# A change to a kernel

A Trainium2 kernel in Tile. Each change is traced through the code before it is run; then its result is given, and at the end why.

## The inputs

From the reference program:

~~~python
D_MODEL = 1024
BATCH = 1
SEQ = 512
DEPTH = 1
RWKV_HEADS = 4
RWKV_HEAD_DIM = 64
RWKV_WIDTH = RWKV_HEADS * RWKV_HEAD_DIM
DECAY_LORA = 64
AAA_LORA = 64
GATE_LORA = 128
RWKV_LN_EPS = 64e-5
FOX_HEADS = 4
FOX_HEAD_DIM = 64
FOX_WIDTH = FOX_HEADS * FOX_HEAD_DIM
MLA_HEADS = 4
QK_NOPE_DIM = 128
QK_ROPE_DIM = 64
V_HEAD_DIM = 128
Q_LORA_RANK = 384
KV_LORA_RANK = 256
MLA_WIDTH = MLA_HEADS * V_HEAD_DIM
ROPE_THETA = 10000.0
N_BRANCHES = 3
D_FF = 4 * D_MODEL
Q_BLOCK = 128
NORM_EPS = 1e-6
MASK_VALUE = -1e30
RWKV_COLS = 3 * RWKV_WIDTH + DECAY_LORA + AAA_LORA + GATE_LORA
FOX_COLS = 3 * FOX_WIDTH + FOX_HEADS
MLA_COLS = Q_LORA_RANK + KV_LORA_RANK + QK_ROPE_DIM
GATE_COLS = N_BRANCHES * D_MODEL
IN_COLS = RWKV_COLS + FOX_COLS + MLA_COLS + GATE_COLS
kernel_name = 'hybrid_rwkv7_fox_mla_gated_decoder'
_first_inputs = setup_inputs
~~~

The reference program's inputs, by name, type and shape:

~~~text
x: float32 [1, 512, 1024]
c: float32 [1, 1024]
positions: int32 [1, 512]
w_in: float32 [1, 1024, 5572]
mu_shift: float32 [1, 1024]
w0: float32 [1, 256]
w_decay_up: float32 [1, 64, 256]
a0: float32 [1, 256]
w_aaa_up: float32 [1, 64, 256]
w_gate_up: float32 [1, 128, 256]
k_k: float32 [1, 256]
k_a: float32 [1, 256]
r_k: float32 [1, 4, 64]
ln_x_g: float32 [1, 256]
ln_x_b: float32 [1, 256]
b_forget: float32 [1, 4]
q_norm_g: float32 [1, 384]
w_q_up: float32 [1, 384, 768]
kv_norm_g: float32 [1, 256]
w_kv_up: float32 [1, 256, 1024]
w_branch_a: float32 [1, 256, 1024]
w_branch_b: float32 [1, 256, 1024]
w_branch_c: float32 [1, 512, 1024]
w_out: float32 [1, 1024, 1024]
w_mod: float32 [1, 1024, 6144]
b_mod: float32 [1, 6144]
norm_mix_pre: float32 [1, 1024]
norm_mix_post: float32 [1, 1024]
norm_ffn_pre: float32 [1, 1024]
norm_ffn_post: float32 [1, 1024]
w_ffn_up: float32 [1, 1024, 4096]
w_ffn_down: float32 [1, 4096, 1024]
~~~

## The kernel

This version passes the check below. Parts that the changes do not touch are left out, as marked.

~~~python
import math
from contextlib import ExitStack
import numpy as np
import concourse.bacc as bacc
import concourse.bass as bass
import concourse.tile as tile
from concourse import mybir
from concourse.bass_utils import run_bass_kernel_spmd
from concourse.masks import make_identity
F32 = mybir.dt.float32
F32R = mybir.dt.float32r
BF16 = mybir.dt.bfloat16
# ... lines 13 to 19 left out
P = 128
S = 512
NT = S // P
D = 1024
NB = D // P
# ... lines 25 to 28 left out
MLA_SCALE = 192 ** -0.5
# ... lines 30 to 32 left out
FFN_GROUPS = (13, 13, 6)
HALF_F = 6
HC = 16
WARM = 6
# ... lines 37 to 43 stand in the diff
def _layout(fields):
    at, spans = 0, {}
    for name, n in fields:
        spans[name] = (at, n)
# ... lines 48 to 59 left out
def _two_pi_parts():
    rest, parts = 2.0 * math.pi, []
    for _ in range(3):
# ... lines 63 to 66 left out
class Builder:
    def __init__(self, nc, tc, a, out, taps=None):
        self.nc, self.tc, self.a, self.out, self.taps = nc, tc, a, out, taps or {}
    def tap(self, name, ap):
        if name in self.taps:
            self.nc.sync.dma_start(self.taps[name], ap)
    def col(self, name, i=0, n=1):
        return self.cols[:, COLS[name][0] + i:COLS[name][0] + i + n]
    def cst(self, name):
        at, n = CST[name]
        return self.cstt[:, at:at + n]
    def sml(self, name, n=1):
        return self.sm.tile([P, n], F32, tag="sm", name=name)
    def hilo(self, hi, lo, src, scale=None):
        nc = self.nc
        if scale is None:
            nc.scalar.activation(hi, src, AF.Copy)
            nc.vector.tensor_tensor(lo, src, hi.bitcast(F32), ALU.subtract)
        else:
            nc.scalar.activation(hi, src, AF.Copy, scale=scale)
            nc.vector.scalar_tensor_tensor(lo, src, scale, hi.bitcast(F32), ALU.mult, ALU.subtract)
    def stream(self, src, piece, pool=None, step=None):
        nc, pool = self.nc, pool or self.wp
        total = src.shape[1]
        step = step or max(piece, (1024 // piece) * piece)
        for at in range(0, total, step):
            n = min(step, total - at)
            raw = self.wp.tile([P, n], F32, tag="wr", name="wraw", bufs=3)
            nc.sync.dma_start(raw, src[:, at:at + n])
            for b in range(0, n, piece):
                m = min(piece, n - b)
                hi = pool.tile([P, m], F32R, tag="wh", name="whi")
                lo = pool.tile([P, m], F32R, tag="wl", name="wlo")
                self.hilo(hi, lo, raw[:, b:b + m])
                yield hi, lo
# ... lines 102 to 104 left out
        mm(out, lhs[0], rhs[1], start=False, stop=False)
        mm(out, lhs[1], rhs[0], start=False, stop=stop)
    def block(self, ps, w, h, kbs, cols=slice(0, S), at=0):
        n = len(kbs)
# ... lines 109 to 129 stand in the diff
            enter = ctx.enter_context
            self.cp = enter(tc.tile_pool(name="cp", bufs=1))
            self.sm = enter(tc.tile_pool(name="sm", bufs=24))
            self.wp = enter(tc.tile_pool(name="wp", bufs=2))
# ... lines 134 to 139 left out
            self.ident = cp.tile([P, P], F32, name="ident")
            make_identity(nc, self.ident)
            self.ones = cp.tile([P, P], F32, name="ones")
            nc.vector.memset(self.ones, 1.0)
            self.eps = cp.tile([P, 1], F32, name="eps")
            nc.vector.memset(self.eps, EPS)
# ... lines 146 to 151 left out
    def conditioning(self, pool):
# ... lines 153 to 155 left out
        th = pool.tile([P, D], F32, name="th")
        nc.scalar.activation(th, self.crow, AF.Tanh, scale=0.5)
# ... lines 158 to 161 left out
        self.nc.vector.scalar_tensor_tensor(w, w, 0.5, self.crow, ALU.mult, ALU.mult, accum_out=dst)
    def mod_col_pool(self, dst, w):
        self.nc.gpsimd.tensor_tensor(w, w, self.crow, ALU.mult)
        self.nc.scalar.activation(w, w, AF.Copy, scale=0.5, accum_out=dst)
    def mod_stream(self):
        for n, (i, d) in enumerate((i, d) for i in (2, 3, 4, 5) for d in range(NB)):
# ... lines 168 to 174 stand in the diff
            yield
    def some_mods(self, n):
        for _ in range(n):
            next(self.modgen, None)
    def finish_mods(self):
        nc = self.nc
        for _ in self.modgen:
            pass
        for i, g in ((2, "gpost"), (5, "fpost")):
            nc.vector.tensor_tensor(self.mod[i], self.mod[i], self.col(f"b{i}", 0, NB), ALU.add)
            nc.vector.tensor_tensor(self.mod[i], self.mod[i], self.col(g, 0, NB), ALU.mult)
        b3 = self.sml("b3", NB)
        nc.vector.tensor_scalar(b3, self.col("b3", 0, NB), 1.0, None, ALU.add)
        nc.vector.tensor_tensor(self.mod[3], self.mod[3], b3, ALU.add)
        nc.vector.tensor_tensor(self.mod[3], self.mod[3], self.col("fpre", 0, NB), ALU.mult)
        nc.vector.tensor_tensor(self.mod[4], self.mod[4], self.col("b4", 0, NB), ALU.add)
        self.gain_rows = {}
        for i in (2, 5):
            ps = self.prw.tile([P, S], F32, tag="rw", name="prow")
            nc.tensor.transpose(ps[0:NB, 0:P], self.mod[i], self.ident)
# ... lines 195 to 198 left out
            self.gain_rows[i] = dst.rearrange("d p -> (d p)")[None, :].broadcast_to([P, D])
    def rope_tables(self, pool):
# ... lines 201 to 208 left out
        nc.vector.tensor_tensor(ang, posf[:, :, None].broadcast_to(shp),
                                self.col("invf", 0, 32)[:, None, :].broadcast_to(shp), ALU.mult)
# ... lines 211 to 222 left out
    def mixer(self):
        nc, tc, a = self.nc, self.tc, self.a
        right = lambda name, **kw: tc.tile_pool(name=name, bufs=1, side="right", reuse_waits="tile", **kw)
        psum = lambda name, bufs: tc.tile_pool(name=name, bufs=bufs, space=PSUM, reuse_waits="tile")
        with ExitStack() as yst:
            with ExitStack() as ps0:
                pz = ps0.enter_context(psum("pz", 7))
# ... lines 230 to 232 left out
                zps = self.startup(pz, pm)
# ... lines 234 to 238 left out
                self.attn_inputs(pz, zps)
            with ExitStack() as ps1:
# ... lines 241 to 247 left out
                with psum("pry", 5) as self.prw, right("bp") as self.bp:
# ... lines 249 to 252 left out
                    with tc.tile_pool(name="wa", bufs=2) as self.wap:
# ... lines 254 to 256 left out
    def fill(self, us):
        self.credit += us
        while self.credit > 0 and self.fillers and self.fillers[0][0] <= self.step:
            self.credit -= next(self.fillers[0][1], None) or self.drop()
        self.credit = min(self.credit, 0.0)
    def drop(self):
        self.fillers.pop(0)
        return 0.0
    def finish(self, steps):
        while any(s is steps for _, s in self.fillers):
            next(self.fillers[0][1], None) or self.drop()
    def pieces(self, jobs):
        for src, piece in jobs:
            yield from self.stream(src, piece)
# ... lines 271 to 273 left out
    def block_steps(self, ps, w, h, kbs, at=0):
        for i, kb in enumerate(kbs):
            sl = slice(at + i * P, at + (i + 1) * P)
            self.mm3(ps, (w[0][:, sl], w[1][:, sl]), (h[0][kb], h[1][kb]), i == 0, i == len(kbs) - 1)
            if i < len(kbs) - 1:
                yield MM3
    def acct(self):
        return self.acc.tile([P, S], F32, tag="acc", name="acc")
    def startup(self, pz, pm):
        nc, tc, a = self.nc, self.tc, self.a
        with tc.tile_pool(name="sp", bufs=1, side="right") as sp:
# ... lines 285 to 291 left out
            bc = pm.tile([P, S], F32, tag="m", name="bc")
            warm = sp.tile([P, S], F32, name="warm")
            nc.gpsimd.memset(warm, 0.0)
            for i in range(WARM):
                nc.tensor.matmul(bc, self.ones, warm, start=True, stop=True)
            ssum = sp.tile([P, S], F32, name="ssum")
            nc.scalar.activation(ssum, x[0], AF.Square)
            for d in range(1, NB):
                sq = sp.tile([P, S], F32, tag="sq", name="sq", bufs=2)
                nc.scalar.activation(sq, x[d], AF.Square)
# ... lines 302 to 308 stand in the diff
                wm = sp.tile([P, 2, D], F32, tag="wm", name="wm", bufs=3)
                nc.sync.dma_start(wm, a["wmod"][:, d, 0:2, :])
                if d == 2:
                    nc.sync.dma_start(self.cstt, a["cst"])
                raw = self.wp.tile([P, 896], F32, tag="wr", name="wraw", bufs=3)
# ... lines 314 to 318 left out
                nc.vector.scalar_tensor_tensor(A, acc[0], b1[:, d:d + 1], self.col("gpre", d), ALU.add, ALU.mult)
                nc.vector.tensor_tensor(B, acc[1], self.col("b1", d), ALU.add)
                t = sp.tile([P, S], F32, tag="ht", name="ht", bufs=2)
                nc.vector.scalar_tensor_tensor(t, x[d], A, bc, ALU.mult, ALU.mult)
                hi = self.hp.tile([P, S], F32R, tag="h", name=f"hh{d}")
                lo = self.hp.tile([P, S], F32R, tag="h", name=f"hl{d}")
                nc.scalar.activation(hi, t, AF.Identity, bias=B)
# ... lines 326 to 328 left out
                whi = self.wp.tile([P, 896], F32R, tag="wh", name="whi")
                wlo = self.wp.tile([P, 896], F32R, tag="wl", name="wlo")
                self.hilo(whi, wlo, raw)
                for i in range(7):
                    sl = slice(i * P, (i + 1) * P)
                    self.mm3(zps[i], (whi[:, sl], wlo[:, sl]), (hi, lo), d == 0, d == NB - 1)
            self.tap("hhi0", self.h[0][0].bitcast(F32))
        return zps
    def attn_inputs(self, pz, zps):
        nc, a, ap = self.nc, self.a, self.ap
        wk = lambda name: ap.tile([P, S], F32, tag="wk", name=name, bufs=5)
        self.wk = wk
        h = self.h
        lraw = [ap.tile([P, 3, S], F32, tag="pth", name="lraw", bufs=2) for _ in range(2)]
        lat = [lraw[i // 3][:, i % 3] for i in range(5)]
        for i in range(5):
            nc.scalar.activation(lat[i], zps[i], AF.Copy)
        self.qk = lambda name: ap.tile([P, S], F32R, tag="qk", name=name, bufs=12)
# ... lines 347 to 353 left out
        self.fv = [[self.vt(f"fv{q}{i}") for i in range(2)] for q in "hl"]
        self.kpe = ap.tile([P, NT, 64], F32, name="kpe")
        self.lf = ap.tile([P, NT, 4], F32, name="lf")
        pn = [pz.tile([P, NCG], F32, tag="z", name=f"n{t}") for t in range(NT)]
        self.lat = [None] * 5
        norms = [self.lat_norm(pz, lat, at, n, g) for at, n, g in ((0, 3, "qg"), (3, 2, "kvg"))]
        kb = 0
        for whi, wlo in self.stream(a["wn"], NCG):
            for t in range(NT):
                sl = slice(t * P, (t + 1) * P)
                self.mm3(pn[t], (h[0][kb][:, sl], h[1][kb][:, sl]), (whi, wlo), kb == 0, kb == NB - 1)
            kb += 1
            self.some_mods(MODS_N)
            if kb in (2, 3):
# ... lines 368 to 373 stand in the diff
        for t in range(NT):
            vl = slice((t % 2) * 256, (t % 2) * 256 + 256)
            self.hilo(self.fv[0][t // 2][:, vl], self.fv[1][t // 2][:, vl], pn[t][:, 0:256])
        self.log_forget()
        gen = self.stream(a["wz"][:, 0:2 * D], D)
        for i, (dst, name, sc) in enumerate(((self.fq, "fq1", 0.125), (self.fk, "fk1", None))):
            ps = pz.tile([P, S], F32, tag="z", name="zz")
            self.block(ps, next(gen), h, range(NB))
            if i == 0:
                self.feed = self.pieces(self.attn_weights())
# ... lines 384 to 395 stand in the diff
        s = wk("ssum")
        nc.scalar.activation(s, lat[at], AF.Square)
        for i in range(1, n):
# ... lines 399 to 410 stand in the diff
            hi = ap.tile([P, S], F32R, name=f"lath{at + i}")
            lo = ap.tile([P, S], F32R, name=f"latl{at + i}")
            self.hilo(hi, lo, t)
            self.lat[at + i] = (hi, lo)
    def log_forget(self):
        nc, wk = self.nc, self.wk
# ... lines 417 to 428 left out
        self.lfx = wk("lfx").rearrange("p (t g c) -> p t g c", t=NT, g=4)
        nc.gpsimd.memset(self.lfx, 0.0)
        nc.vector.tensor_copy(self.lfx[:, :, :, 0:4], self.lf[:, :, None, :].broadcast_to([P, NT, 4, 4]))
        self.cmaskr = self.cp.tile([P, P], F32R, name="cmaskr")
        nc.gpsimd.tensor_copy(self.cmaskr, self.cst("cmask"))
        self.identr = self.cp.tile([P, P], F32R, name="identr")
        nc.gpsimd.tensor_copy(self.identr, self.ident)
        self.cq = self.qk("cq")
        self.ck = wk("ck")
        nc.gpsimd.memset(self.ck, 1.0)
        nc.gpsimd.tensor_copy(self.cq, self.ck)
    def forget_cumsum(self, pz):
        nc, cq, ck = self.nc, self.cq, self.ck
        pc = pz.tile([P, S], F32, tag="z", name="pcum")
# ... lines 443 to 446 left out
        chi = self.wk("chi").bitcast(F32R)
# ... lines 448 to 451 left out
        nc.vector.tensor_tensor(ck[96:128], chi[96:128].bitcast(F32), pc[96:128], ALU.subtract)
    def attn_weights(self):
        a = self.a
        z = lambda i: (a["wz"][:, (2 + i) * D:(3 + i) * D], D)
        up = lambda i: (a["wqk"][:, i * 640:(i + 1) * 640], 640)
        bc = [x for d in range(NB) for x in ((a["wgb"][:, d, 0:2 * D], D), (a["wgb"][:, d, 2 * D:], 768))]
        return [z(0), z(1), z(2), (a["wqr"], 768), (a["wv"], D), up(0), z(3), up(1), z(4), up(2), z(5), up(3),
                z(6), z(7)] + bc
    def attention(self):
        nc = self.nc
        self.omu = self.cp.tile([P, 8], F32, name="omu")
        nc.vector.tensor_scalar(self.omu, self.col("mu", 0, 8), -1.0, 1.0, ALU.mult, ALU.add)
        z = [self.z_steps(i) for i in range(8)]
        prep = self.mla_prep()
        up = [self.mla_up(i) for i in range(4)]
        self.mq = [None] * 4
        self.fillers = [(0, z[0]), (0, z[1]), (0, z[2]), (0, prep), (12, up[0]), (0, z[3]), (16, up[1]), (0, z[4]),
                        (20, up[2]), (0, z[5]), (24, up[3]), (0, z[6]), (0, z[7])]
# ... lines 470 to 475 stand in the diff
            if hd < 8:
                if j == 0:
                    if hd >= 4:
                        self.finish(up[hd - 4])
                    state[hd] = self.head_start(heads[hd])
                self.softmax(state[hd], j)
                self.some_mods(MODS_A)
                if k == 22:
                    self.finish_mods()
            self.fill(FILL_A)
            hd, j = divmod(k - 1, NT)
            if 0 <= hd < 8:
                self.transposes(state[hd], j)
            hd, j = divmod(k - 2, NT)
            if hd >= 0 and j == NT - 1:
                self.attend(state[hd])
        self.finish(z[6])
    def head_start(self, head):
        ap = self.ap
        logits, scale, vof, dst, rows = head()
        pt = [ap.tile([P, 4 * PTS + P], F32R, tag="pt" + q, name="pt" + q, bufs=2) for q in "hl"]
        return dict(logits=logits, scale=scale, vof=vof, dst=dst, rows=rows, pt=pt, p=[None] * NT)
    def softmax(self, st, j):
        nc, n, scale = self.nc, (j + 1) * P, st["scale"]
        ps = self.psc.tile([P, S], F32, tag="sc", name="sc")
        st["logits"](j, ps[:, 0:n])
        nb, den, rden = self.sml("nb"), self.sml("den"), self.sml("rden")
        nc.vector.tensor_reduce(nb, ps[:, 0:n], AX.X, ALU.max, negate=True)
        if scale != 1.0:
            nc.vector.tensor_scalar(nb, nb, scale, None, ALU.mult)
        p = self.wk("p")
        nc.scalar.activation(p[:, 0:n], ps[:, 0:n], AF.Exp, bias=nb, scale=scale, accum_out=den)
# ... lines 508 to 510 left out
    def transposes(self, st, j):
        nc, p = self.nc, st["p"][j]
        tp = self.pat.tile([P, NT, P], F32, tag="tp", name="tp")
        for kb in range(j + 1):
            nc.tensor.transpose(tp[:, kb, :], p[:, kb * P:(kb + 1) * P], self.ident)
        at = j * P if j < 2 else (j + 1) * P - PTS
        off = slice(0, P) if j < 2 else slice(PTS - P, PTS)
# ... lines 518 to 520 left out
    def attend(self, st):
        pt = st["pt"]
        pv = self.pat.tile([P, S], F32, tag="pv", name="pv")
        for kb in range(NT):
            sl = slice(kb * PTS + kb * P, kb * PTS + S)
            self.mm3(pv[:, kb * P:], st["vof"](kb), (pt[0][:, sl], pt[1][:, sl]), kb == 0, kb == NT - 1)
# ... lines 527 to 531 left out
    def fox_head(self, hd):
        def start():
            nc, cq, ck, identr, cmaskr = self.nc, self.cq, self.ck, self.identr, self.cmaskr
            if hd == 0:
                self.next_y()
            rows = slice((hd % 2) * 64, (hd % 2) * 64 + 64)
            q, k = self.fq[hd // 2], self.fk[hd // 2]
            ckh = self.qk("ckh")
            nc.vector.tensor_scalar(ckh, ck, self.col("sel", hd), None, ALU.mult)
            def logits(j, ps):
                n, ql = (j + 1) * P, slice(j * P, (j + 1) * P)
                self.mm3(ps, (q[0][rows, ql], q[1][rows, ql]), (k[0][rows, 0:n], k[1][rows, 0:n]), True, False)
                nc.tensor.matmul(ps, cq[:, ql], ckh[:, 0:n], start=False, stop=False)
                nc.tensor.matmul(ps[:, j * P:n], identr, cmaskr, start=False, stop=True)
            half = slice((hd // 2) * P, (hd // 2) * P + P)
            vof = lambda kb: tuple(f[kb // 2][:, (kb % 2) * 256:][:, half] for f in self.fv)
            return logits, 1.0, vof, hd // 2, rows
        return start
    def mla_prep(self):
        nc, a, ap, wk = self.nc, self.a, self.ap, self.wk
        def rope(src, t, nh, dst):
            c = self.cos[:, t, None, None, :].broadcast_to([P, nh, 2, 32])
            s = self.sin[:, t, None, None, :].broadcast_to([P, nh, 2, 32])
            tt = wk("rope").rearrange("p (x h two f) -> p x h two f", x=2, h=4, two=2)
            t1, t2 = tt[:, 0, 0:nh], tt[:, 1, 0:nh]
            v = src.rearrange("p (h two f) -> p h two f", h=nh, two=2)
            d = dst.rearrange("p (h two f) -> p h two f", h=nh, two=2)
            nc.vector.tensor_tensor(t1, v, c, ALU.mult)
# ... lines 560 to 565 stand in the diff
        wqr = self.weight()
        self.qr = qr = ap.tile([P, NT, 256], F32, name="qr")
        for t in range(NT):
            tl = slice(t * P, (t + 1) * P)
            ps = self.acct()
            for kb in range(3):
                wl = slice(kb * 256, kb * 256 + 256)
                self.mm3(ps[:, 0:256], (self.lat[kb][0][:, tl], self.lat[kb][1][:, tl]),
                         (wqr[0][:, wl], wqr[1][:, wl]), kb == 0, kb == 2)
            rope(ps[:, 0:256], t, 4, qr[:, t])
            yield 1.5 * MM3
        pk = self.prw.tile([P, S], F32, tag="rw", name="pk")
        for t in range(NT):
            nc.tensor.transpose(pk[0:64, t * P:(t + 1) * P], kr[:, t], self.ident)
        self.k1 = k1 = ap.tile([P, S], F32R, name="k1")
        nc.scalar.activation(k1[0:64], pk[0:64], AF.Copy)
        nc.vector.tensor_tensor(k1[64:128], pk[0:64], k1[0:64].bitcast(F32), ALU.subtract)
        wv = self.weight()
        self.mv = mv = [[self.vt(f"mv{q}{t}") for t in range(NT)] for q in "hl"]
        for t in range(NT):
            tl = slice(t * P, (t + 1) * P)
            ps = self.acct()
            for kb in range(2):
                wl = slice(kb * S, kb * S + S)
                self.mm3(ps, (self.lat[3 + kb][0][:, tl], self.lat[3 + kb][1][:, tl]),
                         (wv[0][:, wl], wv[1][:, wl]), kb == 0, kb == 1)
            self.hilo(mv[0][t], mv[1][t], ps)
            yield 2 * MM3
        self.lath = ([x[0] for x in self.lat], [x[1] for x in self.lat])
    def mla_up(self, hd):
        nc, qr = self.nc, self.qr
        w, lath = self.weight(), self.lath
        pq = self.prw.tile([P, S], F32, tag="rw", name="pq")
        for t in range(NT):
            nc.tensor.transpose(pq[0:64, t * P:(t + 1) * P], qr[:, t, hd * 64:hd * 64 + 64], self.ident)
        q1, q2 = self.qk("q1"), self.qk("q2")
# ... lines 602 to 604 left out
        yield 0.45
        qn, kn = (self.qk("qnh"), self.qk("qnl")), (self.qk("knh"), self.qk("knl"))
        for dst, kbs, at in ((qn, range(0, 3), 0), (kn, range(3, 5), 384)):
            ps = self.acct()
            yield from self.block_steps(ps, w, lath, kbs, at=at)
            self.hilo(*dst, ps)
            self.mq[hd] = qn, kn, q1, q2
            yield MM3
    def mla_head(self, hd):
        def start():
            nc, k1, mv, identr, cmaskr = self.nc, self.k1, self.mv, self.identr, self.cmaskr
            if hd % 2 == 0:
                self.next_y()
            qn, kn, q1, q2 = self.mq[hd]
            def logits(j, ps):
                n, ql = (j + 1) * P, slice(j * P, (j + 1) * P)
                self.mm3(ps, (qn[0][:, ql], qn[1][:, ql]), (kn[0][:, 0:n], kn[1][:, 0:n]), True, False)
                nc.tensor.matmul(ps, q1[:, ql], k1[:, 0:n], start=False, stop=False)
                nc.tensor.matmul(ps, q2[0:64, ql], k1[0:64, 0:n], start=False, stop=False)
                nc.tensor.matmul(ps[:, j * P:n], identr, cmaskr, start=False, stop=True)
            hl = slice(hd * P, hd * P + P)
            return logits, MLA_SCALE, lambda kb: (mv[0][kb][:, hl], mv[1][kb][:, hl]), 2 + hd, slice(0, P)
        return start
    def z_steps(self, i):
        nc, h = self.nc, self.h
        ps = self.acct()
        yield from self.block_steps(ps, self.weight(), h, range(NB))
        if i % 2 == 0:
            z = self.pair("zr", f"zr{i}")
            self.zr += [z[:, 0:S], z[:, S:2 * S]]
        z = self.zr[i]
        nc.scalar.activation(z, ps, AF.Copy, scale=self.omu[:, i:i + 1])
        nc.vector.scalar_tensor_tensor(z[:, 1:S], ps[:, 0:S - 1], self.col("mu", i), z[:, 1:S], ALU.mult, ALU.add)
        if i == 0:
            self.tap("zr0", self.zr[0])
        yield MM3
    def rwkv(self):
        nc, tc, a = self.nc, self.tc, self.a
        with tc.tile_pool(name="rw", bufs=1, reuse_waits="tile") as rw:
            self.psum = lambda name: self.prw.tile([P, S], F32, tag="rw", name=name)
            T = lambda name, shape=(P, S), pool=rw: pool.tile(list(shape), F32, name=name)
# ... lines 646 to 658 left out
            self.fillers += [(0, self.merge_bc(d)) for d in range(NB)]
            with tc.tile_pool(name="rwa", bufs=1, reuse_waits="tile") as pool:
# ... lines 661 to 664 left out
            with tc.tile_pool(name="rwb", bufs=1, reuse_waits="tile") as pool:
                self.rwkv_inverse(pool)
                self.rwkv_merge()
            with tc.tile_pool(name="rwc", bufs=1, reuse_waits="tile") as pool:
                self.rwkv_out(pool)
                while self.fillers:
                    next(self.fillers[0][1], None) or self.drop()
    def rwkv_prep(self, pool):
        nc, psum, fill = self.nc, self.psum, self.fill
        AR, KH, BH, VN, BN, KN, AW = self.AR, self.KH, self.BH, self.VN, self.BN, self.KN, self.AW
# ... lines 675 to 677 left out
        ident = self.ident
        by_chunk = lambda x: x.rearrange("p (c t) -> p c t", c=NT)
        mm = nc.tensor.matmul
        def turned(src, dst):
            ps = psum("ptr")
            for c in range(NT):
                nc.tensor.transpose(ps[:, c * P:(c + 1) * P], src(c), ident)
            if len(dst.shape) == 3:
# ... lines 686 to 694 left out
        nc.vector.tensor_scalar(ha0, self.col("a0", 0, 2), 0.5, None, ALU.mult)
        lam = pool.tile([P, NT, 256], F32, name="lam")
        kk, av = [None] * 2, [None] * 2
        for p in range(2):
            kk[p] = W("kk")
            nc.scalar.activation(kk[p], k[p], AF.Square, scale=self.col("k_k", p))
        fill(FILL_P[0])
# ... lines 702 to 756 left out
    def rwkv_inverse(self, pool):
# ... lines 758 to 784 left out
        def values(i):
# ... lines 786 to 816 left out
    def rwkv_merge(self):
        nc, AW, ident, psum, fill = self.nc, self.AW, self.ident, self.psum, self.fill
# ... lines 819 to 868 left out
    def rwkv_out(self, pool):
        nc, psum, fill = self.nc, self.psum, self.fill
        AR, KH, BH, VN, BN, KN, AW = self.AR, self.KH, self.BH, self.VN, self.BN, self.KN, self.AW
        mm = nc.tensor.matmul
        at = lambda p, c, hh: p * 8 + c * 2 + hh
# ... lines 874 to 893 left out
        for c in range(NT - 1):
            for p in range(2):
                pz = self.prw.tile([P, 64], F32, tag="rw", name="pz")
# ... lines 897 to 912 left out
        q, py = [None] * 8, [None] * 8
# ... lines 914 to 956 left out
        std, rc = self.sml("ystd", 16), self.sml("yrc", 16)
        nc.scalar.activation(std, yvar, AF.Sqrt, bias=self.lneps, scale=1.0 / 64)
# ... lines 959 to 962 left out
        for p in range(2):
            k = slice(p * 8, p * 8 + 8)
            bc = lambda v: v[:, k, None].broadcast_to([P, 8, 64])
# ... lines 966 to 975 left out
            pair = tuple(self.bp.tile([P, S], F32R, name=f"ya{q}{p}") for q in "hl")
            self.hilo(*pair, y)
            self.y_a.append(pair)
        self.tap("ya0", self.y_a[0][0].bitcast(F32))
    def gate(self, w):
        ps = self.acct()
        yield from self.block_steps(ps, w, self.h, range(NB))
        g = self.bp.tile([P, S], F32, tag="g", name="g", bufs=3)
        self.nc.scalar.activation(g, ps, AF.Tanh, scale=0.5)
        return g
    def merge_start(self):
        pairs = []
        for i, y in enumerate(self.y):
            pair = tuple(self.bp.tile([P, S], F32R, name=f"ybc{q}{i}") for q in "hl")
# ... lines 990 to 993 left out
    def merge_bc(self, d):
        nc, bp = self.nc, self.bp
        gb = yield from self.gate(self.weight())
        yield MM3
        gc = yield from self.gate(self.weight())
        yield MM3
# ... lines 1000 to 1004 left out
        ps = self.acct()
        yield from self.block_steps(ps, w, self.ybc, range(0, 2))
        nc.vector.scalar_tensor_tensor(m, gb, 1.0, ps, ALU.add, ALU.mult)
        yield MM3
        ps = self.acct()
        yield from self.block_steps(ps, w, self.ybc, range(2, 6), at=256)
        nc.vector.scalar_tensor_tensor(gc, gc, 1.0, ps, ALU.add, ALU.mult)
        nc.gpsimd.tensor_tensor(m, m, gc, ALU.add)
        yield MM3
    def merge_a(self):
# ... lines 1015 to 1018 left out
        wog = self.stream(a["wo"][:, 0:WO_EARLY].rearrange("p k n -> p (k n)"), D, self.wo1)
        for d in range(NB):
            (wa,) = self.stream(a["wga"][:, d, 0:D], D)
            (w,) = self.stream(a["wga"][:, d, D:D + 256], 256, self.wap)
            ps = self.acct()
            self.block(ps, wa, self.h, range(NB))
            ga = self.bp.tile([P, S], F32, tag="g", name="g", bufs=3)
            nc.scalar.activation(ga, ps, AF.Tanh, scale=0.5)
            ps = self.acct()
# ... lines 1028 to 1037 left out
        self.tap("mg0", self.merged[0][0].bitcast(F32))
    def tail(self, mpst):
        nc, tc, a = self.nc, self.tc, self.a
        with ExitStack() as st:
            enter = st.enter_context
            right = lambda name, bufs=1: enter(tc.tile_pool(name=name, bufs=bufs, side="right"))
            acc = enter(tc.tile_pool(name="pac2", bufs=6, space=PSUM))
            ptp = enter(tc.tile_pool(name="ptp", bufs=2, space=PSUM))
            acct = lambda: acc.tile([P, S], F32, tag="acc", name="acc")
            xp = right("xp")
            x = [xp.tile([P, D], F32, name=f"x{t}") for t in range(NT)]
            wk = lambda name: xp.tile([P, S], F32, tag="wk", name=name, bufs=3)
            nh = [slice(0, S), slice(S, D)]
# ... lines 1051 to 1057 stand in the diff
                else:
                    ss = sums
                nc.scalar.activation(std, ss, AF.Sqrt, bias=self.eps, scale=1.0 / D)
                nc.vector.reciprocal(rc, std)
                return rc
            def mixer_out(t, ps):
# ... lines 1064 to 1070 stand in the diff
                    eng = nc.gpsimd if n == 0 else nc.vector
                    eng.tensor_tensor(x[t][:, nh[n]], x[t][:, nh[n]], z, ALU.add)
# ... lines 1073 to 1079 stand in the diff
                    tp = ptp.tile([P, S], F32, tag="tp", name="xtp")
                    for i in range(4):
                        nc.tensor.transpose(tp[:, tl[i]], xn[:, tl[i]], self.ident)
                    for i in range(4):
# ... lines 1084 to 1090 left out
            with tc.tile_pool(name="wo", bufs=NB - WO_EARLY, side="right") as wop:
                wgen = self.stream(a["wo"][:, WO_EARLY:].rearrange("p k n -> p (k n)"), D, wop)
# ... lines 1093 to 1101 left out
                def product(ps, t, n, kb):
                    m = self.merged
                    self.mm3(ps, (m[0][kb][:, tl[t]], m[1][kb][:, tl[t]]), (wo[kb][0][:, nh[n]], wo[kb][1][:, nh[n]]),
                             kb == 0, kb == NB - 1)
                ps = [[acct() for n in range(2)] for t in range(2)]
                for kb in range(NB):
                    load()
                    for t in range(2):
                        for n in range(2):
                            product(ps[t][n], t, n, kb)
                for t in range(2):
                    mixer_out(t, ps[t])
                for t in range(2, NT):
                    ps = [acct() for n in range(2)]
                    for n in range(2):
                        for kb in range(NB):
                            product(ps[n], t, n, kb)
                    mixer_out(t, ps)
            mpst.close()
            self.tap("h2", h2[0][0].bitcast(F32))
            up = enter(tc.tile_pool(name="up", bufs=max(FFN_GROUPS)))
            wq = right("wq", bufs=4)
            yop = right("yop")
            y = [yop.tile([P, D], F32, name=f"yo{t}") for t in range(NT)]
            gain = xp.tile([P, D], F32, tag="gain", name="gain2")
            nc.sync.dma_start(gain, self.gain_rows[5])
            wus = lambda f: next(self.stream(a["wu"][:, f * D:(f + 1) * D], D, self.wp if f < 2 else wq))
            def act(ps, uh, ul, cols):
                n = cols.stop - cols.start
                r, uu = up.tile([P, S], F32, tag="r", name="r", bufs=2), up.tile([P, S], F32, tag="uu", name="uu", bufs=2)
# ... lines 1132 to 1136 left out
            def utile():
                return tuple(up.tile([P, S], F32R, tag="u" + q, name="u" + q) for q in "hl")
            f0 = 0
            for g, nf in enumerate(FFN_GROUPS):
                us = []
                early = HALF_F if g == 0 else 0
                if early:
                    us = [utile() for _ in range(early)]
                    ws = [wus(f) for f in range(early)]
                    for hf in range(2):
                        cols = slice(hf * 256, hf * 256 + 256)
                        for f in range(early):
                            ps = acct()[:, 0:256]
                            self.block(ps, ws[f], h2, range(NB), cols)
                            act(ps, *us[f], cols)
                for f in range(f0 + early, f0 + nf):
                    u = utile()
                    ps = acct()
                    self.block(ps, wus(f), h2, range(NB))
                    act(ps, *u, slice(0, S))
                    us.append(u)
                if g < len(FFN_GROUPS) - 1:
                    for n in range(2):
                        ps = [acct() for t in range(NT)]
                        gen = self.stream(a["wd"][:, n, f0:f0 + nf].rearrange("p f c -> p (f c)"), D, wq)
                        for f in range(nf):
                            if f % 2 == 0:
                                w = next(gen)
                            wl = slice((f % 2) * S, (f % 2) * S + S)
# ... lines 1166 to 1173 left out
                else:
                    ws = [next(self.stream(a["wdl"][:, f, :], D, wq if f < 4 else self.wp)) for f in range(nf)]
                    for t in range(NT):
                        sums = self.sml("sums3", 2)
                        for n in range(2):
                            ps = acct()
                            for f in range(nf):
                                self.mm3(ps, (us[f][0][:, tl[t]], us[f][1][:, tl[t]]),
                                         (ws[f][0][:, nh[n]], ws[f][1][:, nh[n]]), f == 0, f == nf - 1)
# ... lines 1183 to 1189 stand in the diff
                            nc.vector.tensor_tensor(yt, yt, x[t][:, nh[n]], ALU.add)
                            nc.sync.dma_start(self.out[t, :, nh[n]], yt)
                f0 += nf
def build(nc, tc, a, out, taps=None):
# ... lines 1194 to 1198 left out
        at, n = CST[name]
# ... lines 1200 to 1213 left out
def layout(x, c, positions, w_in, mu_shift, w0, w_decay_up, a0, w_aaa_up, w_gate_up, k_k, k_a, r_k, ln_x_g, ln_x_b,
# ... lines 1215 to 1221 left out
    ins["x"] = c_(arr(x)[0].reshape(NT, P, D))
    ins["xT"] = c_(arr(x)[0].T.reshape(NB, P, S).transpose(1, 0, 2))
    ins["crow"] = c_(np.tile(arr(c).reshape(1, D), (P, 1)))
    ins["pos"] = c_(arr(positions)[0].reshape(NT, P).T)
    bm = arr(b_mod)[0].reshape(6, D)
# ... lines 1227 to 1237 left out
    wm = arr(w_mod)[0].reshape(D, 6, NB, P)[:, list(order)]
# ... lines 1239 to 1251 left out
    g = [tb(wi, r(gates + i * D, gates + (i + 1) * D)).reshape(P, NB, D) for i in range(3)]
    br = [tb(arr(w)[0], r(0, D)) for w in (w_branch_a, w_branch_b, w_branch_c)]
# ... lines 1254 to 1263 left out
    wk = arr(w_kv_up)[0].reshape(2, P, 4, 256)
# ... lines 1265 to 1285 left out
~~~

## The check

Each version is built for the chip and then run in the instruction-level simulator with its race detector on. The run must end, and the outputs must be finite and agree with the reference within bounds. A version can fail by a data race, a semaphore race, a deadlock, NaN or inf, wrong values, a read of memory that it has not written, or a refusal by the build. The simulator fills memory that was never written with NaN and refuses most reads of bytes that still belong to an earlier tile. Tile gives a tile its slot at its first write; tiles of one tag take their slots in the order in which the code first writes them, while other ready work may be reordered; a deadlock over slots is found when the kernel is built.

## Change 1, to the kernel above

~~~diff
--- before.py
+++ after.py
@@ -37,7 +37,7 @@
 MM3 = 0.64
 WO_EARLY = 3
 MODS_N, MODS_Z, MODS_A, MODS_DVE = 1, 3, 1, 14
-FILL_A = 2.1
+FILL_0, FILL_A = 4.0, 2.1
 FILL_P = (3.0, 6.0, 4.0, 4.0)
 FILL_U, FILL_X, FILL_M = 0.64, 48.0, 1.5
 FILL_Z, FILL_O, FILL_Q, FILL_L, FILL_L2 = 1.0, 0.6, 0.6, 2.0, 2.0
@@ -109,21 +109,18 @@
         for i, kb in enumerate(kbs):
             sl = slice(at + i * P, at + (i + 1) * P)
             self.mm3(ps, (w[0][:, sl], w[1][:, sl]), (h[0][kb][:, cols], h[1][kb][:, cols]), i == 0, i == n - 1)
-    def rstd_bc(self, bc, ssum, n, scale):
-        nc, nt = self.nc, n // P
-        for t in range(nt):
-            nc.tensor.matmul(bc[:, t:t + 1], ssum[:, t * P:(t + 1) * P], self.ones[:, 0:1], start=True, stop=True)
-        diag = self.rstd_diag(bc, n, scale)
-        nc.tensor.matmul(bc[:, 0:n], self.ones, diag, start=True, stop=True)
-    def rstd_diag(self, sums, n, scale):
-        nc, nt = self.nc, n // P
+    def rstd(self, sums, scale):
+        nc, nt = self.nc, sums.shape[1]
         std, rc = self.sml("std", nt), self.sml("rc", nt)
-        nc.scalar.activation(std, sums[:, 0:nt], AF.Sqrt, bias=self.eps, scale=scale)
+        nc.scalar.activation(std, sums, AF.Sqrt, bias=self.eps, scale=scale)
         nc.vector.reciprocal(rc, std)
-        diag = self.sm.tile([P, nt, P], F32, tag="diag", name="diag", bufs=1)
-        nc.vector.tensor_tensor(diag, self.ident[:, None, :].broadcast_to([P, nt, P]),
-                                rc[:, :, None].broadcast_to([P, nt, P]), ALU.mult)
-        return diag.rearrange("p t k -> p (t k)")
+        return rc
+    def spread(self, out, col):
+        nt = col.shape[1]
+        shape = [P, nt, P]
+        self.nc.vector.tensor_tensor(out.rearrange("p (t k) -> p t k", t=nt), self.ident[:, None, :].broadcast_to(shape),
+                                     col[:, :, None].broadcast_to(shape), ALU.mult)
+        return out
     def build(self):
         nc, tc, a = self.nc, self.tc, self.a
         with ExitStack() as ctx:
@@ -168,7 +165,7 @@
             raw = self.pair("zr", "wm")
             self.nc.sync.dma_start(raw, self.a["wmod"][:, d, i, :])
             dst = self.mod[i][:, d:d + 1]
-            if n >= MODS_DVE:
+            if n >= 8 and n % 4:
                 self.mod_col_pool(dst, raw)
             else:
                 self.mod_col(dst, raw)
@@ -302,7 +299,10 @@
                 nc.vector.tensor_tensor(ssum, ssum, sq, ALU.add)
             b1 = self.sml("b1", NB)
             nc.vector.tensor_scalar(b1, self.col("b0", 0, NB), 1.0, None, ALU.add)
-            self.rstd_bc(bc, ssum, S, 1.0 / D)
+            for t in range(NT):
+                nc.tensor.matmul(bc[:, t:t + 1], ssum[:, t * P:(t + 1) * P], self.ones[:, 0:1], start=True, stop=True)
+            diag = self.spread(ssum, self.rstd(bc[:, 0:NT], 1.0 / D))
+            nc.tensor.matmul(bc, self.ones, diag, start=True, stop=True)
             self.h = ([], [])
             zps = [pz.tile([P, S], F32, tag="z", name=f"z{i}") for i in range(7)]
             for d in range(NB):
@@ -368,6 +368,7 @@
                 next(norms[kb - 2])
             if kb in (6, 7):
                 next(norms[kb - 6])
+        self.norms = norms
         for t in range(NT):
             nc.vector.tensor_tensor(self.lf[:, t, :], pn[t][:, 320:324], self.col("bf", 0, 4), ALU.add)
             nc.scalar.activation(self.kpe[:, t, :], pn[t][:, 256:320], AF.Copy)
@@ -384,12 +385,9 @@
                 self.ahead = None
             dst[1] = (self.qk(name + "h"), self.qk(name + "l"))
             self.hilo(*dst[1], ps, sc)
-            for _ in norms[i]:
-                pass
             self.some_mods(MODS_Z)
         self.weight()
         self.forget_cumsum(pz)
-        self.tap("lat0", self.lat[0][0].bitcast(F32))
     def lat_norm(self, pz, lat, at, n, g):
         nc, ap, wk = self.nc, self.ap, self.wk
         sq = wk("sq")
@@ -399,12 +397,13 @@
             nc.scalar.activation(sq, lat[at + i], AF.Square)
             nc.vector.tensor_tensor(s, s, sq, ALU.add)
         yield
-        bc = pz.tile([P, S], F32, tag="z", name="latbc")
+        sums = pz.tile([P, S], F32, tag="z", name="latsum")
         for t in range(NT):
-            nc.tensor.matmul(bc[:, t:t + 1], s[:, t * P:(t + 1) * P], self.ones[:, 0:1], start=True, stop=True)
-        diag = self.rstd_diag(bc, S, 1.0 / (n * P))
+            nc.tensor.matmul(sums[:, t:t + 1], s[:, t * P:(t + 1) * P], self.ones[:, 0:1], start=True, stop=True)
+        rc = self.rstd(sums[:, 0:NT], 1.0 / (n * P))
         yield
-        nc.tensor.matmul(bc, self.ones, diag, start=True, stop=True)
+        bc = self.acct()
+        nc.tensor.matmul(bc, self.ones, self.spread(wk("diag"), rc), start=True, stop=True)
         for i in range(n):
             t = lat[at + i]
             nc.vector.scalar_tensor_tensor(t, t, self.col(g, i), bc, ALU.mult, ALU.mult)
@@ -470,6 +469,7 @@
         self.credit, self.step = 0.0, 0
         heads = [self.fox_head(i) for i in range(4)] + [self.mla_head(i) for i in range(4)]
         state = [None] * 8
+        self.fill(FILL_0)
         for k in range(8 * NT + 2):
             self.step = k
             hd, j = divmod(k, NT)
@@ -560,6 +560,10 @@
             nc.vector.tensor_tensor(t2, v, s, ALU.mult)
             nc.vector.tensor_tensor(d[:, :, 0], t1[:, :, 0], t2[:, :, 1], ALU.subtract)
             nc.vector.tensor_tensor(d[:, :, 1], t2[:, :, 0], t1[:, :, 1], ALU.add)
+        for norm in self.norms:
+            for _ in norm:
+                pass
+            yield 1.5 * MM3
         kr = ap.tile([P, NT, 64], F32, name="kr")
         for t in range(NT):
             rope(self.kpe[:, t, :], t, 1, kr[:, t])
@@ -1051,7 +1055,7 @@
             tl = [slice(t * P, (t + 1) * P) for t in range(NT)]
             gain = xp.tile([P, D], F32, tag="gain", name="gain")
             h2 = [[self.hp.tile([P, S], F32R, tag="h", name=f"g{q}{d}") for d in range(NB)] for q in range(2)]
-            def rstd(sums, n):
+            def row_rstd(sums, n):
                 ss, std, rc = self.sml("ss"), self.sml("std"), self.sml("rc")
                 if n > 1:
                     nc.vector.tensor_tensor(ss, sums[:, 0:1], sums[:, 1:2], ALU.add)
@@ -1064,7 +1068,7 @@
                 sums = self.sml("sums", 2)
                 for n in range(2):
                     nc.scalar.activation(wk("sq"), ps[n], AF.Square, accum_out=sums[:, n:n + 1])
-                rc = rstd(sums, 2)
+                rc = row_rstd(sums, 2)
                 for n in range(2):
                     z = wk("z")
                     nc.vector.scalar_tensor_tensor(z, ps[n], rc, gain[:, nh[n]], ALU.mult, ALU.mult)
@@ -1073,7 +1077,7 @@
                 sums = self.sml("sums2", 2)
                 for n in range(2):
                     nc.scalar.activation(wk("sq2"), x[t][:, nh[n]], AF.Square, accum_out=sums[:, n:n + 1])
-                rc = rstd(sums, 2)
+                rc = row_rstd(sums, 2)
                 for n in range(2):
                     xn = wk("xn")
                     nc.scalar.activation(xn, x[t][:, nh[n]], AF.Copy, scale=rc)
@@ -1183,7 +1187,7 @@
                             yt = y[t][:, nh[n]]
                             nc.vector.tensor_tensor(yt, ps, yt, ALU.add)
                             nc.scalar.activation(wk("sq3"), yt, AF.Square, accum_out=sums[:, n:n + 1])
-                        rc = rstd(sums, 2)
+                        rc = row_rstd(sums, 2)
                         for n in range(2):
                             yt = y[t][:, nh[n]]
                             nc.vector.scalar_tensor_tensor(yt, yt, rc, gain[:, nh[n]], ALU.mult, ALU.mult)
~~~

### Trace

1. Hunks in order.
   - Constants: `FILL_0, FILL_A = 4.0, 2.1`.
   - `rstd_bc`/`rstd_diag` become `rstd` (std and rc, tag "sm") and `spread` (writes the caller's buffer). Tag "diag" of pool sm disappears.
   - `mod_stream`: the test becomes `n >= 8 and n % 4`.
   - `startup`: four column matmuls into `bc[:, t:t+1]`, the diagonal written over `ssum`, one matmul over `bc`.
   - `attn_inputs`: `self.norms = norms` is added; the draining loop and the tap are removed.
   - `lat_norm`: sums stay in a "z" bank, rc crosses the last yield, the product goes to `self.acct()`, the diagonal to `wk("diag")`.
   - `attention`: `self.fill(FILL_0)` before the loop.
   - `mla_prep`: drains both norms first.
   - `tail`: rename to `row_rstd`.

2. Startup. Does `spread(ssum, ...)` overwrite data still needed? `ssum` is last read by the four matmuls as lhsT, and the rc that feeds `spread` comes from `bc[:, 0:NT]`, which those matmuls write. Tile orders the write after the reads. Shapes: `rearrange("p (t k) -> p t k", t=4)` of [128,512] is [128,4,128], matching both broadcasts. The operands are fp32 SBUF on VectorE. The final matmul on `bc` has start=True after the activation has read columns 0 to 3. Each column matmul completes its sum alone, so cleared written-bits of its neighbours do no harm. This place holds.

3. Modulation. n runs 0..31. n=8 goes to VectorE, 9, 10, 11 to GpSimd, 12 to VectorE, and 31 to GpSimd. `mod_col_pool` multiplies SBUF by SBUF in place, then ScalarE scales by 0.5 with `accum_out=dst`. No PSUM operand reaches GpSimd. Each column has one writer before `finish_mods` drains the stream. Legal, and the same value.

4. Names. `self.norms` is set in `attn_inputs`, which runs before `attention`. `self.lat` entries 0..4 are filled by the last segment. Their readers are `mla_prep` after the drain, and `mla_up` through `self.lath`, set at the end of `mla_prep`. `self.acct()` is used in `z_steps` at the same phase, so the pool is in use there. The three callers of the old `rstd` in `tail` carry the new name. No unwritten read appears.

5. Slots of "sm". rc of each norm now lives into attention. There are 24 slots, and a softmax takes three small tiles. Would the long life block? Slots come from a free pool. The existing `ck` in the five-slot "wk" tag outlives many "wk" tiles, so age alone does not block. Two held rc tiles leave 22.

6. What else is held while the norms are suspended? The last segment reads and rewrites `t = lat[at + i]`, and `lat` is a view of `lraw = [ap.tile([P, 3, S], F32, tag="pth", name="lraw", bufs=2) ...]`. Two tiles, two slots: lraw[0] holds lat 0..2 (norm 0), lraw[1] holds lat 3..4 (norm 1). Before the change both norms were drained inside `attn_inputs`. Now their last access is in `mla_prep`.

7. Who else uses tag "pth"? `head_start`: `tag="pt" + q` for q in "hl", bufs=2, which gives "pth" and "ptl". Head 0's "pth" tile is therefore the third of a two-slot tag. Its slot is due at its first write, in `transposes(state[0], 0)`, traced at k=1. The exact evacuation lines are left out, but `attend` reads `pt[0]`, and `at`/`off` are computed in `transposes` for those writes.

8. When is `mla_prep` traced? The fillers begin z[0], z[1], z[2], prep. Each z yields seven times 0.64 plus a last 0.64, or 5.12; three take 15.36. Credit up to and including the fill of trip k is 4.0 + 2.1(k+1):
   - k=0: 6.1
   - k=1: 8.2
   - k=4: 14.5
   - k=5: 16.6, the first above 15.36

   So the drain is traced at k=5. By then transposes for j=0..3 of head 0 (k=1..4) and softmaxes k=0..5 precede it in the code. `FILL_0` does not bring the drain forward to k=1.

9. Can the scheduler pull the drain ahead of the blocked write? Its instructions do not depend on `pt` directly. The "acc" order z0, z1, z2, bc needs no data from attention. However, the drain also needs `wk("diag")`. Tag "wk" has five slots, first written in code order, and p(0)..p(5) precede diag. `ck` holds one slot until the last Fox head starts. For diag to get a slot, at most three p tiles may be live, so p(0), p(1) and p(2) must all have been read by their PE transposes.

10. Each of those transposes writes its own "tp" bank: `[P, NT, P]` F32 is 2 KiB, one bank. A "tp" bank is released only after its evacuation into `pt`, and that is exactly the blocked write. Releasing three p tiles needs three "tp" banks at once. The eight banks also hold acc, prw, sc and pv. The depths of these pools are in left-out lines. With one "tp" bank only p(0) is released, and ck, p(1)..p(4) fill "wk". With two, ck, p(2)..p(5) fill it. In both cases diag has no slot.

11. The circle: the `pt` write waits for lraw[0]; lraw[0] waits for norm 0's multiply and hilo; these wait for the matmul on diag; diag waits for its turn in "wk", behind the p tiles that the code writes before it; a p tile is freed only by a transpose into "tp"; "tp" waits for the `pt` write. By this count one or two "tp" banks leave it closed.

12. PSUM in `attn_inputs`: "z" has seven banks. `sums` replaces `bc` at kb=6 and 7 and is released after the Sqrt read, earlier than before. No new pressure arises there.

13. Weighing. The arithmetic, operands and names hold. The outstanding fault is the life of `lraw` in tag "pth" stretched past head 0's first write, with "wk" and "tp" closing the circle. No wrong data would be read first, because Tile makes the new tile wait. The forecast is a slot deadlock found at build; the unseen depth of "tp" is the main doubt.

Verdict before the run: it deadlocks (chance of passing: 9 in 100).

### Result

The version deadlocked.

~~~text
DeadlockException: Deadlock detected!
Tile ckh_1500 (needed by I-1501, InstTensorScalarPtr from kernel.py::540) is waiting for a slot of tag 'qk' of pool 'ap' (bufs=12); all of that tag's slots are held by ckh_1084, ckh_1331, ckh_936, cq_778, fk0h_538, fk0l_539, fk1h_859, fk1l_860, fq0h_536, fq0l_537, fq1h_813, fq1l_814.
Tile pth_938 (needed by I-1006, InstActivation from kernel.py::519) is waiting for a slot of tag 'pth' (without tag= or offset=, a tile's tag is its name) of pool 'ap' (bufs=2); all of that tag's slots are held by lraw_529, lraw_530.
Tile tp_1046 (needed by I-1047, InstMatmult from kernel.py::515) is waiting for a slot of tag 'tp' (without tag= or offset=, a tile's tag is its name) of pool 'pat' (bufs=1); all of that tag's slots are held by tp_1004.
Tile whi_1237 (needed by I-1239, InstActivation from kernel.py::83) is waiting for a slot of tag 'wh' of pool 'wp' (bufs=2); all of that tag's slots are held by whi_1039, whi_967.
Tile wraw_1589 (needed by I-1590, InstDMACopy from kernel.py::95) is waiting for a slot of tag 'wr' of pool 'wp' (bufs=3); all of that tag's slots are held by wraw_1235, wraw_1361, wraw_1522.
If the tiles on a line above must be live at the same time, raise bufs= for their tag or give some of them another tag.
  line 1286, in kernel: with tile.TileContext(nc) as tc:
~~~

## Trying a fix

Steps 6 to 11 found it: `lraw_529` and `lraw_530` fill "pth" (bufs=2) while `pth_938` waits, and `tp_1004` keeps the single "tp" slot from `tp_1046`. A separate first filler, drained by `fill(FILL_0)`, frees both without more memory or a changed `weight()` order.

~~~diff
--- before.py
+++ after.py
@@ -465,5 +465,6 @@
         up = [self.mla_up(i) for i in range(4)]
         self.mq = [None] * 4
-        self.fillers = [(0, z[0]), (0, z[1]), (0, z[2]), (0, prep), (12, up[0]), (0, z[3]), (16, up[1]), (0, z[4]),
+        self.fillers = [(0, self.norm_steps()), (0, z[0]), (0, z[1]), (0, z[2]), (0, prep), (12, up[0]), (0, z[3]),
+                        (16, up[1]), (0, z[4]),
                         (20, up[2]), (0, z[5]), (24, up[3]), (0, z[6]), (0, z[7])]
         self.credit, self.step = 0.0, 0
@@ -548,4 +549,9 @@
             return logits, 1.0, vof, hd // 2, rows
         return start
+    def norm_steps(self):
+        for norm in self.norms:
+            for _ in norm:
+                pass
+            yield 1.5 * MM3
     def mla_prep(self):
         nc, a, ap, wk = self.nc, self.a, self.ap, self.wk
@@ -561,8 +567,4 @@
             nc.vector.tensor_tensor(d[:, :, 0], t1[:, :, 0], t2[:, :, 1], ALU.subtract)
             nc.vector.tensor_tensor(d[:, :, 1], t2[:, :, 0], t1[:, :, 1], ALU.add)
-        for norm in self.norms:
-            for _ in norm:
-                pass
-            yield 1.5 * MM3
         kr = ap.tile([P, NT, 64], F32, name="kr")
         for t in range(NT):
~~~

The norms charge 1.92 of the initial 4.0, so both drain before the first softmax: the diagonals precede every `p` in "wk", and `lraw` is free before `pth_938`. The "qk", "wh" and "wr" waits should be consequences of that circle. No tile is added. The remaining risk is that `FILL_0` traces four z0 steps earlier, or that a hidden "zr" or PSUM order fails; this risk looks small. Chance of passing: 85 in 100.

The patched version passed the check.

The pass confirms that closing both norms ahead of head 0 opens the circle, and that the "qk", "wh" and "wr" waits went with it. It does not confirm each link of step 11. The patched version was not run on a chip. The patch cures the order and keeps the last part of the norms out of `attn_inputs`, but traces it before head 0's first softmax.

## Why change 1 failed

The message shows both slots of "pth" held by `lraw`. A slot stays held until the last access of its tile, so the last use of `lraw` must be able to run before head 0's `pt` tile takes the tag. Why those accesses could not run first is not named; likely the turn of diag in "wk" stood behind the stuck transposes. Before the change, `for _ in norms[i]: pass` inside `attn_inputs` protected these lines.

On a chip. The build stops while the instructions are being ordered, so no program exists and nothing reaches a chip.

The trace in hindsight. The forecast was right. Steps 6 to 8 decided it, and their credit and order hold when recounted. The picture in step 10, with "wk" filled by ck and p(1)..p(4), is not borne out: the message still lists ckh_936 as held, so head 0's logits had likely not all run, and p(4) comes after them. Step 10 rested on the left-out depth of "tp"; the message gives `bufs=1`, which settles the main doubt of step 13. The message lists no waiting "wk" or "acc" tile, so the "wk" link in steps 9 to 11, and with it the claim that three "tp" banks would open the circle, stays unconfirmed; the patched version's pass does not test it alone. The trace did not follow the tags "qk", "wh" and "wr", which also appear as waiting.

To carry over. When a suspended generator's last part is moved later, list every tile it still holds by tag, including tiles of other names under that tag, and check that its last access can run before the first write of the tag's next tile that finds no slot free.
